# A change to a kernel

A Trainium2 kernel in Tile. Each change is traced through the code before it is run; then its result is given, and at the end why.

## The inputs

From the reference program:

~~~python
D_MODEL = 1024
BATCH = 1
SEQ = 256
DEPTH = 1
MEM_LEN = 256
MEM_HEADS = 4
MEM_HEAD_DIM = D_MODEL // MEM_HEADS
A_HEADS = 8
A_HEAD_DIM = 64
A_WIDTH = A_HEADS * A_HEAD_DIM
MOBA_BLOCK = 256
MOBA_TOPK = 3
B_HEADS = 4
B_QK_DIM = 64
B_V_DIM = 2 * B_QK_DIM
B_QK_WIDTH = B_HEADS * 2 * B_QK_DIM
B_WIDTH = B_HEADS * B_V_DIM
MIX_WIDTH = A_WIDTH + B_WIDTH
IN_WIDTH = 3 * A_WIDTH + 2 * B_QK_WIDTH + B_WIDTH
IN_SPLITS = [A_WIDTH, 2 * A_WIDTH, 3 * A_WIDTH, 3 * A_WIDTH + B_QK_WIDTH, 3 * A_WIDTH + 2 * B_QK_WIDTH]
N_ATT_HEADS = A_HEADS + B_HEADS
REL_BUCKETS = 32
REL_MAX_DIST = 128
D_FF = -(-8 * D_MODEL // (3 * 256)) * 256
Q_BLOCK = 128
EPS = 1e-6
NEG_INF = -1e30
kernel_name = "hybrid_moba_diffattn_parallel_heads"
_drawn_inputs = setup_inputs
def setup_inputs(seed: int = 0) -> dict:
    key = jax.random.key(seed)
    ks = jax.random.split(key, 24)
    f32 = jnp.float32
    def w(k, shape, fan_in):
        return jax.random.normal(k, shape, f32) * (fan_in ** -0.5)
    def gain(k, shape):
        return 1.0 + 0.02 * jax.random.normal(k, shape, f32)
    return {
        "x": jax.random.normal(ks[0], (BATCH, SEQ, D_MODEL), f32),
        "mem": jax.random.normal(ks[1], (BATCH, MEM_LEN, D_MODEL), f32),
        "mix_norm_g": gain(ks[2], (DEPTH, D_MODEL)),
        "w_in": w(ks[3], (DEPTH, D_MODEL, IN_WIDTH), D_MODEL),
        "moba_out_g": gain(ks[4], (DEPTH, A_WIDTH)),
        "diff_lambda": 0.1 * jax.random.normal(ks[5], (DEPTH, 4, B_QK_DIM), f32),
        "diff_subln_g": gain(ks[6], (DEPTH, B_V_DIM)),
        "w_out": w(ks[7], (DEPTH, MIX_WIDTH, D_MODEL), MIX_WIDTH),
        "rel_bias_table": 0.5 * jax.random.normal(ks[8], (REL_BUCKETS, N_ATT_HEADS), f32),
        "cross_norm_g": gain(ks[9], (DEPTH, D_MODEL)),
        "mem_norm_g": gain(ks[10], (DEPTH, D_MODEL)),
        "w_cq": w(ks[11], (DEPTH, D_MODEL, MEM_HEADS * MEM_HEAD_DIM), D_MODEL),
        "w_ck": w(ks[12], (DEPTH, D_MODEL, MEM_HEADS * MEM_HEAD_DIM), D_MODEL),
        "w_cv": w(ks[13], (DEPTH, D_MODEL, MEM_HEADS * MEM_HEAD_DIM), D_MODEL),
        "w_co": w(ks[14], (DEPTH, MEM_HEADS * MEM_HEAD_DIM, D_MODEL), MEM_HEADS * MEM_HEAD_DIM),
        "ffn_norm_g": gain(ks[15], (DEPTH, D_MODEL)),
        "w_gate": w(ks[16], (DEPTH, D_MODEL, D_FF), D_MODEL),
        "w_up": w(ks[17], (DEPTH, D_MODEL, D_FF), D_MODEL),
        "w_down": w(ks[18], (DEPTH, D_FF, D_MODEL), D_FF),
        "final_norm_g": gain(ks[19], (D_MODEL,)),
    }
def setup_inputs(seed=0):
    import zlib
    import numpy as np
    out = dict(_drawn_inputs(seed))
    spreads = {}
    factors = {'moba_out_g': 5.146,
     'diff_subln_g': 5.799,
     'cross_norm_g': 8.0,
     'mem_norm_g': 8.0,
     'ffn_norm_g': 4.955,
     'final_norm_g': 2.853}
    for name, (base, spread) in spreads.items():
        noise = np.random.default_rng([zlib.crc32(name.encode()), seed]).standard_normal(out[name].shape)
        drawn = base * np.exp(spread * noise) if base else spread * noise
        out[name] = __import__('jax').numpy.asarray(drawn.astype(out[name].dtype))
    for name, factor in factors.items():
        out[name] = (out[name] * factor).astype(out[name].dtype)
    return out
~~~

## The kernel

This version passes the check below. Lines that stand in the diff are not repeated here, as marked.

~~~python
import math
from contextlib import ExitStack
import numpy as np
import concourse.bass as bass
import concourse.tile as tile
from concourse import mybir
from concourse.masks import make_identity
from concourse._compat import with_exitstack
FT = mybir.dt.float32
FR = mybir.dt.float32r
AF = mybir.ActivationFunctionType
OP = mybir.AluOpType
AX = mybir.AxisListType
P = 128
D = 1024
S = 256
KT = D // P
FF = 2816
NFF = FF // P
EPS = 1e-6
NEG = -1e30
LAMBDA_INIT = 0.8 - 0.6 * math.exp(0.0)
def rel_buckets():
    n = np.arange(S)
    big = np.maximum(n, 16).astype(np.float32) / np.float32(16)
    large = 16 + (np.log(big) / np.float32(math.log(128 / 16)) * np.float32(16)).astype(np.int32)
    return np.where(n < 16, n, np.minimum(large, 31))
@with_exitstack
def layer(ctx: ExitStack, tc: tile.TileContext, x, mem, mix_norm_g, w_in, moba_out_g, diff_lambda,
          diff_subln_g, w_out, rel_bias_table, cross_norm_g, mem_norm_g, w_cq, w_ck, w_cv, w_co,
          ffn_norm_g, w_gate, w_up, w_down, final_norm_g, out):
    nc = tc.nc
    ctx.enter_context(tc.manual_schedule())
    const = ctx.enter_context(tc.tile_pool(name="const", bufs=1))
    slots = ctx.enter_context(tc.tile_pool(name="slots", bufs=1))
    wpool = ctx.enter_context(tc.tile_pool(name="wpool", bufs=3))
    small = ctx.enter_context(tc.tile_pool(name="small", bufs=3))
    dram = ctx.enter_context(tc.tile_pool(name="dram", bufs=1, space=bass.MemoryType.DRAM))
    ps = ctx.enter_context(tc.tile_pool(name="ps", bufs=1, space=bass.MemoryType.PSUM))
    def slot(i, dt=FR):
        return slots.tile([P, KT, S], dt, name=f"b{i}", tag=f"b{i}")
    def acc(name="acc"):
        return ps.tile([P, 2, 256], FT, name=name, tag="acc", bufs=3)
    def att(name="att"):
        return ps.tile([P, 2, 256], FT, name=name, tag="att", bufs=3)
    def obank(name="ob"):
        return ps.tile([P, 512], FT, name=name, tag="ob", bufs=2)
    chunks = []
    def cols(w, c):
        return w[0, :, c * 256:(c + 1) * 256].rearrange("(k p) c -> p k c", p=P), (KT, 256)
    def rows(w, r, c, nk, nc_):
        return (w[0, r * P:(r + nk) * P, c * nc_:(c + 1) * nc_].rearrange("(k p) c -> p k c", p=P),
                (nk, nc_))
    for base in (0, 6):
        qk = [cols(w_in, base + i) for i in range(4)]
        chunks += [qk[0], qk[2], qk[1], qk[3]]
# ... lines 57 to 70 stand in the diff
            return
        state["dma"] = i + 1
        src, (a, b) = chunks[i]
        t = wpool.tile([P, a, b], FT, name="wr", tag="wr")
        n = a // parts
# ... lines 76 to 139 stand in the diff
    bias = mx.tile([P, 12, 256], FT, name="bias")
    sd = strip_d[:, :, :]
    for q in range(P // NR):
# ... lines 143 to 156 stand in the diff
        r = const.tile([P, n], FT, name=name)
# ... lines 158 to 164 stand in the diff
            nc.tensor.matmul(pr[:, 0, t * P:(t + 1) * P], ones, dg, start=True, stop=True)
        R = const.tile([P, 1, 256], FT, name=name)
        nc.scalar.activation(R[:, 0, :], pr[:, 0, :], AF.Copy)
        return R
    def transposed(src, j, bank):
# ... lines 170 to 177 stand in the diff
            nc.scalar.activation(dH[:, k, :], srcs[:, a, :], AF.Copy, scale=g(gi + k))
            nc.vector.scalar_tensor_tensor(dL[:, k, :], srcs[:, a, :], g(gi + k), dH[:, k, :],
                                           op0=OP.mult, op1=OP.subtract)
# ... lines 181 to 266 stand in the diff
            nc.vector.tensor_tensor_reduce(out=e[:, cs], in0=b[:, cs], in1=bias[:, bh, (1 - t) * P:256],
                                           op0=OP.add, op1=OP.min, scale=-1.0, scalar=3e38,
                                           accum_out=nm[:, t:t + 1])
        for t in range(2):
            cs = slice(t * P, t * P + (t + 1) * P)
# ... lines 272 to 291 stand in the diff
            cs = slice(t * P, t * P + (t + 1) * P)
# ... lines 293 to 364 stand in the diff
            for t in range(2):
                nc.tensor.transpose(bank[:, a, t * P:(t + 1) * P],
                                    on[:, e // 4, t, (e % 4) * P:(e % 4 + 1) * P], ident)
        for a in range(2):
            e = 2 * e2 + a
            gi = g(G_MOBA + e) if e < 4 else g(G_SUB)
# ... lines 371 to 430 stand in the diff
            xs = xT[:, 2 * i:2 * i + 2, :]
            nc.vector.tensor_tensor(xs, o, xs, op=OP.add)
            split_g(dH, dL, i, xs, gi)
# ... lines 434 to 446 stand in the diff
                                 start=a == 0, stop=a == 1)
# ... lines 448 to 469 stand in the diff
            n = 0
            for kt in (2 * hd, 2 * hd + 1):
                for a, k in ((q2[0], KH), (q2[1], KH), (q2[0], KL)):
                    nc.tensor.matmul(b[:, t, :], a[:, kt, t * P:(t + 1) * P], k[:, kt, :],
                                     start=n == 0, stop=n == 5)
                    n += 1
# ... lines 476 to 482 stand in the diff
        rc = small.tile([P, 2], FT, name="rc", tag="rc", bufs=4)
        nc.vector.reciprocal(rc, lc[:, hd, :])
# ... lines 485 to 594 stand in the diff
_OUTS = [((1, 256, 1024), 'float32')]
def kernel(**inputs):
    import numpy as _np
    import concourse.bacc as _bacc
    import concourse.tile as _tile
    from concourse import mybir as _mybir
    from concourse.bass_utils import run_bass_kernel_spmd as _run
    nc = _bacc.Bacc("TRN2", target_bir_lowering=False, num_devices=1)
    arrays, args = {}, []
    for name in _INS:
        a = _np.ascontiguousarray(inputs[name])
        arrays[f"in_{name}_dram"] = a
        args.append(nc.dram_tensor(f"in_{name}_dram", a.shape, _mybir.dt.from_np(a.dtype),
                                   kind="ExternalInput").ap())
    for i, (shape, dtype) in enumerate(_OUTS):
        dt = _mybir.dt.from_np(_np.dtype(dtype))
        args.append(nc.dram_tensor(f"out_{i}_dram", shape, dt, kind="ExternalOutput").ap())
    with _tile.TileContext(nc) as tc:
        layer(tc, *args)
    r = _run(nc, [arrays], core_ids=[0])
    return r.results[0]["out_0_dram"]
~~~

## The check

Each version is built for the chip and then run in the instruction-level simulator with its race detector on. The run must end, and the outputs must be finite and agree with the reference within bounds. A version can fail by a data race, a semaphore race, a deadlock, NaN or inf, wrong values, a read of memory that it has not written, or a refusal by the build. The simulator fills memory that was never written with NaN and refuses most reads of bytes that still belong to an earlier tile. Tile gives a tile its slot at its first write; tiles of one tag take their slots in the order in which the code first writes them, while other ready work may be reordered; a deadlock over slots is found when the kernel is built.

## Change 1, to the kernel above

~~~diff
--- before.py
+++ after.py
@@ -57,14 +57,17 @@
         v0 = 2 if base == 0 else 5
         chunks += [rows(w_in, 0, v0, 4, 512), rows(w_in, 4, v0, 4, 512)]
     chunks += [cols(w_ck, i) for i in range(4)]
-    chunks += [rows(w_cv, 4 * k, c, 4, 512) for c in range(2) for k in range(2)]
-    for w in (w_out, w_cq, w_co):
+    chunks += [rows(w_cv, 4 * k, 0, 4, 512) for k in range(2)]
+    for w in (w_out, w_cq):
         chunks += [cols(w, i) for i in range(4)]
+    chunks += [rows(w_cv, 4 * k, 1, 4, 512) for k in range(2)]
+    chunks += [cols(w_co, i) for i in range(4)]
     for j in range(NFF // 2):
         chunks += [cols(w_gate, j), cols(w_up, j)]
     chunks += [rows(w_down, 2 * j, 0, 2, 1024) for j in range(NFF // 2)]
+    NP = 4
     raws, ready = {}, {}
-    state = {"dma": 0, "split": 0, "use": 0}
+    state = {"dma": 0, "part": 0, "use": 0, "done": 0, "slot": 0, "credit": 0.0}
     def wdma(parts=1):
         i = state["dma"]
         if i >= len(chunks):
@@ -76,64 +79,98 @@
         for q in range(parts):
             nc.sync.dma_start(t[:, q * n:(q + 1) * n, :], src[:, q * n:(q + 1) * n, :])
         raws[i] = t
-    def wsplit(parts=2):
-        i = state["split"]
+    def wpart():
+        i, q = divmod(state["part"], NP)
         if i >= len(chunks):
             return
-        state["split"] = i + 1
-        _, (a, b) = chunks[i]
-        t = raws.pop(i)
-        h = wpool.tile([P, a, b], FR, name="wh", tag="wh")
-        l = wpool.tile([P, a, b], FR, name="wl", tag="wl")
-        n = a // parts
-        for q in range(parts):
-            s = slice(q * n, (q + 1) * n)
-            nc.scalar.activation(h[:, s, :], t[:, s, :], AF.Copy)
-            nc.vector.tensor_tensor(l[:, s, :], t[:, s, :], h[:, s, :], op=OP.subtract)
-        ready[i] = (h, l)
-        wdma()
+        state["part"] += 1
+        a, b = chunks[i][1]
+        if q == 0:
+            ready[i] = (wpool.tile([P, a, b], FR, name="wh", tag="wh"),
+                        wpool.tile([P, a, b], FR, name="wl", tag="wl"))
+        n = a * b // NP
+        t, h, l = (v.rearrange("p a b -> p (a b)")[:, q * n:(q + 1) * n] for v in (raws[i], *ready[i]))
+        nc.scalar.activation(h, t, AF.Copy)
+        nc.vector.tensor_tensor(l, t, h, op=OP.subtract)
+        if q == NP - 1:
+            raws.pop(i)
+            wdma()
+    todo = {}
+    def at(slot, fn, *args):
+        todo.setdefault(max(slot, state["slot"] + 1), []).append((fn, args))
+    def later(n, fn, *args):
+        at(state["slot"] + n, fn, *args)
+    def tick():
+        state["slot"] += 1
+        for fn, args in todo.pop(state["slot"], ()):
+            fn(*args)
+        use = state["use"]
+        lead = state["part"] - NP * use
+        state["credit"] += 1.0 if use == 1 else 0.5 if lead >= 6 else 0.75
+        while state["credit"] >= 1.0:
+            state["credit"] -= 1.0
+            if state["part"] < NP * (state["done"] + 3):
+                wpart()
     def wuse():
         i = state["use"]
         state["use"] = i + 1
-        while state["split"] < min(i + 3, len(chunks)):
-            wsplit()
+        while state["part"] < NP * (i + 1):
+            wpart()
         return ready.pop(i)
+    def run(steps, done=True):
+        for n, (fn, args) in enumerate(steps):
+            fn(*args)
+            if done and n == len(steps) - 1:
+                state["done"] += 1
+            tick()
+    gvA = const.tile([8, P], FT, name="gvA")
+    nc.scalar.dma_start(gvA, mix_norm_g[0].rearrange("(k p) -> k p", p=P))
     xn = slot(0, FT)
-    for t in range(2):
-        nc.sync.dma_start(xn[:, 4 * t:4 * t + 4, :].rearrange("p a b -> p (a b)"),
-                          x[0, t * P:(t + 1) * P, :])
-    wdma(4)
+    xv = xn.rearrange("p a b -> p (a b)").rearrange("p (t c) -> p t c", t=2)
+    xsrc = x[0].rearrange("(t p) c -> p t c", p=P)
+    nc.sync.dma_start(xv[:, :, 0:512], xsrc[:, :, 0:512])
+    src, (wa_, wb_) = chunks[0]
+    w0 = wpool.tile([P, wa_, wb_], FT, name="wr", tag="wr")
+    nc.sync.dma_start(w0[:, 0:2], src[:, 0:2])
+    nc.sync.dma_start(w0[:, 2:4], src[:, 2:4])
+    nc.sync.dma_start(xv[:, :, 512:1024], xsrc[:, :, 512:1024])
+    nc.sync.dma_start(w0[:, 4:8], src[:, 4:8])
+    raws[0] = w0
+    state["dma"] = 1
     wdma(2)
+    wdma()
     memn = slot(3, FT)
+    warm = const.tile([P, 1], FT, name="warm")
+    nc.vector.memset(warm, 0.0)
+    nc.scalar.activation(warm, warm, AF.Exp)
     ident = const.tile([P, P], FT, name="ident")
     make_identity(nc, ident)
     ones = const.tile([P, P], FT, name="ones")
     nc.gpsimd.memset(ones, 1.0)
     mhalf = const.tile([P, 8], FT, name="mhalf")
     nc.gpsimd.memset(mhalf, -0.5)
-    gv = const.tile([37, P], FT, name="gv")
-    r = 0
-    for g in (mix_norm_g, cross_norm_g, mem_norm_g, ffn_norm_g, moba_out_g, diff_subln_g):
-        n = g.shape[1] // P
-        nc.scalar.dma_start(gv[r:r + n, :], g[0].rearrange("(k p) -> k p", p=P))
-        r += n
     tT = const.tile([12, 32], FT, name="tT")
     nc.gpsimd.dma_start(tT, rel_bias_table.rearrange("b h -> h b"))
+    gvB = const.tile([29, P], FT, name="gvB")
+    r = 0
+    for g in (cross_norm_g, mem_norm_g, ffn_norm_g, moba_out_g, diff_subln_g):
+        n = g.shape[1] // P
+        nc.scalar.dma_start(gvB[r:r + n, :], g[0].rearrange("(k p) -> k p", p=P))
+        r += n
     lp = const.tile([P, 4, 64], FT, name="lp")
     nc.gpsimd.dma_start(lp.rearrange("p a b -> p (a b)"),
                         bass.AP(tensor=diff_lambda.tensor, offset=diff_lambda.offset,
                                 ap=[[0, P], [1, 256]]))
     mixer = ExitStack()
     mx = mixer.enter_context(tc.tile_pool(name="mixer", bufs=1))
-    sq = const.tile([P, D], FT, name="sq")
-    strip = sq[0:12, 0:384]
-    nc.vector.memset(strip, NEG)
+    strip = mx.tile([12, 384], FT, name="strip")
+    nc.gpsimd.memset(strip, NEG)
     bk = rel_buckets()
     for b in range(32):
         d = np.nonzero(bk == b)[0]
         if len(d):
             lo, hi = 255 - int(d[-1]), 255 - int(d[0]) + 1
-            nc.vector.tensor_copy(strip[:, lo:hi], tT[:, b:b + 1].to_broadcast([12, hi - lo]))
+            nc.gpsimd.tensor_copy(strip[:, lo:hi], tT[:, b:b + 1].to_broadcast([12, hi - lo]))
     NR = 32
     strip_d = dram.tile([NR, 12, 384], FT, name="strip_d")
     nc.gpsimd.dma_start(strip_d.rearrange("r h c -> h r c"), strip[:, None, :].to_broadcast([12, NR, 384]))
@@ -143,14 +180,18 @@
         nc.gpsimd.dma_start(bias[q * NR:(q + 1) * NR], bass.AP(
             tensor=sd.tensor, offset=sd.offset + 127 - q * NR,
             ap=[[12 * 384 - 1, NR], [384, 12], [1, 256]]))
-    gp = att("gp")
-    nc.tensor.transpose(gp[:, 0, 0:37], gv, ident[:37, :37])
+    sq = const.tile([P, D], FT, name="sq")
     gT = const.tile([P, 37], FT, name="gT")
-    nc.vector.tensor_copy(gT, gp[:, 0, 0:37])
-    nc.vector.tensor_scalar(gT[:, 36:37], gT[:, 36:37], 1.0 - LAMBDA_INIT, None, op0=OP.mult)
     G_MIX, G_CROSS, G_MEM, G_FFN, G_MOBA, G_SUB = 0, 8, 16, 24, 32, 36
     def g(i):
         return gT[:, i:i + 1]
+    def load_g(gv, r, n):
+        gp = acc("gp")
+        nc.tensor.transpose(gp[:, 0, 0:n], gv, ident[:n, :n])
+        nc.vector.tensor_copy(gT[:, r:r + n], gp[:, 0, 0:n])
+    def load_g_rest():
+        load_g(gvB, 8, 29)
+        nc.vector.tensor_scalar(gT[:, 36:37], gT[:, 36:37], 1.0 - LAMBDA_INIT, None, op0=OP.mult)
     def rstd(ssum, n, width, name):
         t = small.tile([P, n], FT, name=name + "v", tag=f"rv{n}")
         nc.vector.tensor_scalar(t, ssum, 1.0 / width, EPS, op0=OP.mult, op1=OP.add)
@@ -158,7 +199,7 @@
         nc.gpsimd.tensor_tensor(r, t, mhalf[:, :n], op=OP.pow)
         return r
     def row_bcast(r2, name):
-        pr = att("pr")
+        pr = obank("pr").rearrange("p (a b) -> p a b", a=2)
         for t in range(2):
             dg = small.tile([P, P], FT, name="dg", tag="dg", bufs=2)
             nc.vector.tensor_scalar(dg, ident, r2[:, t:t + 1], None, op0=OP.mult)
@@ -170,8 +211,7 @@
         for a in range(2):
             for t in range(2):
                 nc.tensor.transpose(bank[:, a, t * P:(t + 1) * P],
-                                    src[:, 4 * t:4 * t + 4, :].rearrange("p a b -> p (a b)")
-                                    [:, (2 * j + a) * P:(2 * j + a + 1) * P], ident)
+                                    src[:, t, (2 * j + a) * P:(2 * j + a + 1) * P], ident)
     def split_g(dH, dL, j, srcs, gi):
         for a in range(2):
             k = 2 * j + a
@@ -181,86 +221,86 @@
     def split(dH, dL, src):
         nc.scalar.activation(dH, src, AF.Copy)
         nc.vector.tensor_tensor(dL, src, dH, op=OP.subtract)
-    def ws(o, w, c, a, kts, start=True, stop=True, group=True):
+    def ws(o, w, a, k, first, last):
         (h, l), (aH, aL) = w, a
-        n = len(kts)
-        for i, k in enumerate(kts):
+        for c in range(2):
             cs = slice(c * P, (c + 1) * P)
             for q, (m, b) in enumerate(((h, aH), (h, aL), (l, aH))):
-                nc.tensor.matmul(o, m[:, k, cs], b[:, k, :],
-                                 start=start and i == 0 and q == 0,
-                                 stop=stop and i == n - 1 and q == 2, skip_group_check=not group)
+                nc.tensor.matmul(o[:, c, :], m[:, k, cs], b[:, k, :], start=first and c == 0 and q == 0,
+                                 stop=last and q == 2, skip_group_check=True)
+    def ws_steps(o, w, a, kts=range(KT)):
+        return [(ws, (o, w, a, k, k == 0, k == KT - 1)) for k in kts]
     def as_(o, a, ka, ts, w, kw, cs, start, stop):
         (aH, aL), (h, l) = a, w
         for q, (m, b) in enumerate(((aH, h), (aL, h), (aH, l))):
             nc.tensor.matmul(o, m[:, ka, ts], b[:, kw, cs], start=start and q == 0,
-                             stop=stop and q == 2)
+                             stop=stop and q == 2, skip_group_check=True)
+    def flat(t):
+        return t.rearrange("p a b -> p (a b)")
     xT = const.tile([P, KT, S], FT, name="xT")
     hH, hL = slot(1), slot(2)
     h = (hH, hL)
-    for j in range(4):
-        bank = (att if j % 2 else acc)()
-        transposed(xn, j, bank)
-        split_g(hH, hL, j, bank, G_MIX)
-        nc.vector.tensor_copy(xT[:, 2 * j:2 * j + 2, :], bank)
-        if j == 0:
-            wsplit(4)
-    ss = const.tile([P, 2], FT, name="ssx")
-    for t in range(2):
-        nc.scalar.activation(sq, xn[:, 4 * t:4 * t + 4, :].rearrange("p a b -> p (a b)"), AF.Square,
-                             accum_out=ss[:, t:t + 1])
-    rx = rstd(ss, 2, D, "rx")
-    wsplit(2)
-    for t in range(2):
-        nc.sync.dma_start(memn[:, 4 * t:4 * t + 4, :].rearrange("p a b -> p (a b)"),
-                          mem[0, t * P:(t + 1) * P, :])
-    ls = const.tile([P, 4], FT, name="ls")
-    for i in range(2):
-        nc.vector.scalar_tensor_tensor(sq[:, :64], lp[:, 2 * i, :], 1.0, lp[:, 2 * i + 1, :], op0=OP.mult,
-                                       op1=OP.mult, accum_out=ls[:, i:i + 1])
-    nc.scalar.activation(ls[:, 2:4], ls[:, 0:2], AF.Exp)
+    xb = {}
+    def x_t(j):
+        xb[j] = att("xb") if j < 3 else obank("xb").rearrange("p (a b) -> p a b", a=2)
+        transposed(xv, j, xb[j])
+        split_g(hH, hL, j, xb[j], G_MIX)
+    def x_keep(j):
+        nc.vector.tensor_copy(xT[:, 2 * j:2 * j + 2, :], xb.pop(j))
+    RX = {}
+    def x_stats():
+        ss = const.tile([P, 2], FT, name="ssx")
+        for t in range(2):
+            nc.scalar.activation(sq, xv[:, t, :], AF.Square, accum_out=ss[:, t:t + 1])
+        RX[1] = rstd(ss, 2, D, "rx")
+    def x_row():
+        RX[0] = row_bcast(RX[1], "RX")
     lam = const.tile([P, 1], FT, name="lam")
-    nc.vector.tensor_sub(lam, ls[:, 2:3], ls[:, 3:4])
-    nc.vector.tensor_scalar(lam, lam, LAMBDA_INIT, None, op0=OP.add)
-    RX = {}
-    def qk_chunk(name, is_q):
-        w = wuse()
-        o = acc()
-        for c in range(2):
-            ws(o[:, c, :], w, c, h, range(KT))
-        if not RX:
-            RX[0] = row_bcast(rx, "RX")
+    def load_lambda():
+        ls = const.tile([P, 4], FT, name="ls")
+        for i in range(2):
+            nc.vector.scalar_tensor_tensor(sq[:, :64], lp[:, 2 * i, :], 1.0, lp[:, 2 * i + 1, :], op0=OP.mult,
+                                           op1=OP.mult, accum_out=ls[:, i:i + 1])
+        nc.scalar.activation(ls[:, 2:4], ls[:, 0:2], AF.Exp)
+        nc.vector.tensor_sub(lam, ls[:, 2:3], ls[:, 3:4])
+        nc.vector.tensor_scalar(lam, lam, LAMBDA_INIT, None, op0=OP.add)
+    def qk_evac(o, name, is_q):
         d = mx.tile([P, 2, 256], FT, name=name, tag="q" if is_q else "k", bufs=2)
         R = RX[0].to_broadcast([P, 2, 256])
         if is_q:
             nc.vector.scalar_tensor_tensor(d, o, 0.125, R, op0=OP.mult, op1=OP.mult)
         else:
             nc.vector.tensor_tensor(d, o, R, op=OP.mult)
-        return d
-    def v_chunk(name):
+        QK[name] = d
+    QK = {}
+    def qk_chunk(name, is_q, delay=1):
+        w = wuse()
+        o = acc()
+        run(ws_steps(o, w, h))
+        later(delay, qk_evac, o, name, is_q)
+    V = slot(7, FT).rearrange("p a b -> p (a b)").rearrange("p (m t c) -> p m t c", m=2, t=2)
+    def as_chunks(a):
         os_ = [acc(), acc()]
         for k4 in range(2):
             w = wuse()
-            for t in range(2):
-                o = os_[t].rearrange("p a b -> p (a b)")
-                for k in range(4):
-                    as_(o, h, 4 * k4 + k, slice(t * P, (t + 1) * P), w, k, slice(0, 512),
-                        k4 == 0 and k == 0, k4 == 1 and k == 3)
-        v = mx.tile([P, 2, 512], FT, name=name, tag="v")
-        for t in range(2):
-            nc.scalar.activation(v[:, t, :], os_[t].rearrange("p a b -> p (a b)"), AF.Copy,
-                                 scale=rx[:, t:t + 1])
-        return v
+            run([(as_, (flat(os_[t]), a, 4 * k4 + k, slice(t * P, (t + 1) * P), w, k, slice(0, 512),
+                        k4 == 0 and k == 0, k4 == 1 and k == 3)) for k in range(4) for t in range(2)])
+        return os_
+    def v_chunk(m):
+        os_ = as_chunks(h)
+        for t in range(2):
+            nc.scalar.activation(V[:, m, t, :], flat(os_[t]), AF.Copy, scale=RX[1][:, t:t + 1])
     lsum = const.tile([P, 16, 2], FT, name="lsum")
     rl = const.tile([P, 16, 2], FT, name="rl")
-    E = {}
-    def logits(i, bh, qT, kT, c, half):
+    E, PT = {}, {}
+    def logits(i, bh, q, k, c, half):
+        qT, kT = QK[q], QK[k]
         rs = slice(half * 64, half * 64 + 64)
-        b = att().rearrange("p a b -> p (a b)")
+        b = flat(att())
         for t in range(2):
             nc.tensor.matmul(b[:, t * P:t * P + (t + 1) * P], qT[rs, c, t * P:(t + 1) * P],
                              kT[rs, c, 0:(t + 1) * P], start=True, stop=True)
-        e = mx.tile([P, 384], FT, name="e", tag="e", bufs=8)
+        e = mx.tile([P, 384], FT, name="e", tag="e", bufs=5)
         nm = small.tile([P, 2], FT, name="nm", tag="nm", bufs=4)
         for t in range(2):
             cs = slice(t * P, t * P + (t + 1) * P)
@@ -272,20 +312,21 @@
             nc.scalar.activation(e[:, cs], e[:, cs], AF.Exp, bias=nm[:, t:t + 1], scale=-1.0,
                                  accum_out=lsum[:, i, t:t + 1])
         E[i] = e
-    def pv(e, v, cs, o, oc):
-        b = att().rearrange("p a b -> p (a b)")
+    def p_t(i):
+        e = E.pop(i)
+        b = flat(att())
         for q in range(3):
             nc.tensor.transpose(b[:, q * P:(q + 1) * P], e[:, q * P:(q + 1) * P], ident)
-        pt = mx.tile([P, 384], FT, name="pt", tag="pt", bufs=2)
-        nc.scalar.activation(pt, b[:, 0:384], AF.Copy)
-        nc.tensor.matmul(o[0][:, oc], pt[:, 0:P], v[:, 0, cs], start=True, stop=True)
-        nc.tensor.matmul(o[1][:, oc], pt[:, P:2 * P], v[:, 0, cs], start=True, stop=False)
-        nc.tensor.matmul(o[1][:, oc], pt[:, 2 * P:3 * P], v[:, 1, cs], start=False, stop=True)
-    def moba_pv(hd, va, o):
-        pv(E.pop(hd), va, slice(hd * 64, hd * 64 + 64), o, slice(hd * 64, hd * 64 + 64))
-    def diff_pv(hd, vb, o):
-        e0, e1 = E.pop(8 + 2 * hd), E.pop(9 + 2 * hd)
+        PT[i] = mx.tile([P, 384], FT, name="pt", tag="pt", bufs=8)
+        nc.scalar.activation(PT[i], b[:, 0:384], AF.Copy)
+    def pv(i, v, o, cs):
+        pt = PT.pop(i)
+        nc.tensor.matmul(o[0][:, cs], pt[:, 0:P], v[:, 0, cs], start=True, stop=True)
+        nc.tensor.matmul(o[1][:, cs], pt[:, P:2 * P], v[:, 0, cs], start=True, stop=False)
+        nc.tensor.matmul(o[1][:, cs], pt[:, 2 * P:3 * P], v[:, 1, cs], start=False, stop=True)
+    def diff_mix(hd):
         i0, i1 = 8 + 2 * hd, 9 + 2 * hd
+        e0, e1 = E[i0], E.pop(i1)
         nc.vector.reciprocal(rl[:, i0:i1 + 1, :], lsum[:, i0:i1 + 1, :])
         nc.vector.tensor_scalar(rl[:, i1, :], rl[:, i1, :], lam, None, op0=OP.mult)
         for t in range(2):
@@ -293,72 +334,37 @@
             nc.vector.tensor_scalar(e1[:, cs], e1[:, cs], rl[:, i1, t:t + 1], None, op0=OP.mult)
             nc.vector.scalar_tensor_tensor(e0[:, cs], e0[:, cs], rl[:, i0, t:t + 1], e1[:, cs],
                                            op0=OP.mult, op1=OP.subtract)
-        pv(e0, vb, slice(hd * P, hd * P + P), o, slice(hd * P, hd * P + P))
-    mixH, mixL = None, None
-    qa, ka = qk_chunk("qa", True), qk_chunk("ka", False)
-    for i in range(4):
-        logits(i, i, qa, ka, i // 2, i % 2)
-    qa, ka = qk_chunk("qa", True), qk_chunk("ka", False)
-    for i in range(4):
-        logits(4 + i, 4 + i, qa, ka, i // 2, i % 2)
-    ssm = const.tile([P, 2], FT, name="ssm")
-    for t in range(2):
-        mt = memn[:, 4 * t:4 * t + 4, :].rearrange("p a b -> p (a b)")
-        nc.scalar.activation(sq, mt, AF.Square, accum_out=ssm[:, t:t + 1])
-    rm = rstd(ssm, 2, D, "rm")
-    for t in range(2):
-        mt = memn[:, 4 * t:4 * t + 4, :].rearrange("p a b -> p (a b)")
-        nc.vector.tensor_scalar(mt, mt, rm[:, t:t + 1], None, op0=OP.mult)
-    va = v_chunk("va")
-    oa = [obank(), obank()]
-    for i in range(4):
-        moba_pv(i, va, oa)
-    mH, mL = slot(4), slot(5)
-    m = (mH, mL)
-    def mem_t(j):
-        bank = att()
-        transposed(memn, j, bank)
-        split_g(mH, mL, j, bank, G_MEM)
-    qb = qk_chunk("qb", True)
-    for i in range(4, 8):
-        moba_pv(i, va, oa)
-    kb = qk_chunk("kb", False)
-    on = mx.tile([P, 2, 2, 512], FT, name="on")
-    nc.vector.reciprocal(rl[:, 0:8, :], lsum[:, 0:8, :])
-    ssa = const.tile([P, 2], FT, name="ssa")
-    for t in range(2):
-        nc.vector.tensor_tensor(on[:, 0, t, :].rearrange("p (h d) -> p h d", d=64),
-                                oa[t].rearrange("p (h d) -> p h d", d=64),
-                                rl[:, 0:8, t:t + 1].to_broadcast([P, 8, 64]), op=OP.mult)
-        nc.scalar.activation(sq[:, :512], on[:, 0, t, :], AF.Square, accum_out=ssa[:, t:t + 1])
-    ra = rstd(ssa, 2, 512, "ra")
-    for i in range(4):
-        logits(8 + i, 8 + i // 2, qb, kb, i // 2, i % 2)
-    for t in range(2):
-        nc.vector.tensor_scalar(on[:, 0, t, :], on[:, 0, t, :], ra[:, t:t + 1], None, op0=OP.mult)
-    qb, kb = qk_chunk("qb", True), qk_chunk("kb", False)
-    for i in range(4):
-        logits(12 + i, 10 + i // 2, qb, kb, i // 2, i % 2)
-    vb = v_chunk("vb")
-    mem_t(0)
-    mem_t(1)
-    ob = [obank(), obank()]
-    diff_pv(0, vb, ob)
-    diff_pv(1, vb, ob)
-    mem_t(2)
-    mem_t(3)
-    KH, KL = slot(0), slot(3)
-    def mem_k(c):
-        w = wuse()
-        o = acc()
-        for q in range(2):
-            ws(o[:, q, :], w, q, m, range(KT))
-        split(KH[:, 2 * c:2 * c + 2, :], KL[:, 2 * c:2 * c + 2, :], o)
-    mem_k(0)
-    diff_pv(2, vb, ob)
-    diff_pv(3, vb, ob)
-    mixH, mixL = slot(1), slot(2)
+    on = slot(6, FT).rearrange("p a b -> p (a b)").rearrange("p (m t c) -> p m t c", m=2, t=2)
+    O = {}
+    def moba_norm():
+        nc.vector.reciprocal(rl[:, 0:8, :], lsum[:, 0:8, :])
+        ssa = const.tile([P, 2], FT, name="ssa")
+        for t in range(2):
+            nc.vector.tensor_tensor(on[:, 0, t, :].rearrange("p (h d) -> p h d", d=64),
+                                    O["a"][t].rearrange("p (h d) -> p h d", d=64),
+                                    rl[:, 0:8, t:t + 1].to_broadcast([P, 8, 64]), op=OP.mult)
+            nc.scalar.activation(sq[:, :512], on[:, 0, t, :], AF.Square, accum_out=ssa[:, t:t + 1])
+        O["ra"] = rstd(ssa, 2, 512, "ra")
+    def moba_scale():
+        for t in range(2):
+            nc.vector.tensor_scalar(on[:, 0, t, :], on[:, 0, t, :], O["ra"][:, t:t + 1], None, op0=OP.mult)
+    def diff_stats():
+        ssb = const.tile([P, 2, 4], FT, name="ssb")
+        for t in range(2):
+            for hd in range(4):
+                nc.scalar.activation(sq[:, :P], O["b"][t][:, hd * P:(hd + 1) * P], AF.Square,
+                                     accum_out=ssb[:, t, hd:hd + 1])
+        O["rb"] = rstd(ssb.rearrange("p a b -> p (a b)"), 8, P, "rb")
+    def diff_scale():
+        for t in range(2):
+            nc.vector.tensor_tensor(on[:, 1, t, :].rearrange("p (h d) -> p h d", d=P),
+                                    O["b"][t].rearrange("p (h d) -> p h d", d=P),
+                                    O["rb"][:, 4 * t:4 * t + 4, None].to_broadcast([P, 4, P]), op=OP.mult)
+    M = {}
     def mix_t(e2):
+        if "mix" not in M:
+            M["mix"] = (slot(1), slot(2))
+        mixH, mixL = M["mix"]
         bank = att()
         for a in range(2):
             e = 2 * e2 + a
@@ -371,60 +377,109 @@
             nc.scalar.activation(mixH[:, e, :], bank[:, a, :], AF.Copy, scale=gi)
             nc.vector.scalar_tensor_tensor(mixL[:, e, :], bank[:, a, :], gi, mixH[:, e, :],
                                            op0=OP.mult, op1=OP.subtract)
-    mem_k(1)
-    ssb = const.tile([P, 2, 4], FT, name="ssb")
+    memv = flat(memn).rearrange("p (t c) -> p t c", t=2)
+    def mem_load():
+        nc.sync.dma_start(memv, mem[0].rearrange("(t p) c -> p t c", p=P))
+    def mem_stats():
+        ssm = const.tile([P, 2], FT, name="ssm")
+        for t in range(2):
+            nc.scalar.activation(sq, memv[:, t, :], AF.Square, accum_out=ssm[:, t:t + 1])
+        M["r"] = rstd(ssm, 2, D, "rm")
+    def mem_scale(t):
+        nc.vector.tensor_scalar(memv[:, t, :], memv[:, t, :], M["r"][:, t:t + 1], None, op0=OP.mult)
+    m = (slot(4), slot(5))
+    def mem_t(j):
+        bank = att()
+        transposed(memv, j, bank)
+        split_g(*m, j, bank, G_MEM)
+    for j in range(4):
+        at(8 + j, x_keep, j)
+    at(4, x_stats)
+    at(7, x_row)
+    at(13, load_g_rest)
+    at(14, load_lambda)
+    at(16, mem_load)
+    for c in range(2):
+        for i in range(4):
+            at(18 + 16 * c + i, logits, 4 * c + i, 4 * c + i, f"qa{c}", f"ka{c}", i // 2, i % 2)
+            at(23 + 16 * c + i, p_t, 4 * c + i)
+    at(43, mem_stats)
     for t in range(2):
-        for hd in range(4):
-            nc.scalar.activation(sq[:, :P], ob[t][:, hd * P:(hd + 1) * P], AF.Square,
-                                 accum_out=ssb[:, t, hd:hd + 1])
-    rb = rstd(ssb.rearrange("p a b -> p (a b)"), 8, P, "rb")
-    mix_t(0)
-    mix_t(1)
-    for t in range(2):
-        nc.vector.tensor_tensor(on[:, 1, t, :].rearrange("p (h d) -> p h d", d=P),
-                                ob[t].rearrange("p (h d) -> p h d", d=P),
-                                rb[:, 4 * t:4 * t + 4, None].to_broadcast([P, 4, P]), op=OP.mult)
-    mem_k(2)
-    mix_t(2)
-    mem_k(3)
-    mix_t(3)
+        at(46 + t, mem_scale, t)
+    def heads(key):
+        O[key] = [obank("oh"), obank("oh")]
+    at(49, heads, "a")
+    for i in range(8):
+        at(50 + i, lambda i: pv(i, V[:, 0], O["a"], slice(i * 64, i * 64 + 64)), i)
+    at(59, moba_norm)
+    for j in range(4):
+        at(60 + j, mem_t, j)
+    at(64, moba_scale)
+    for c in range(2):
+        for i in range(4):
+            at(66 + 16 * c + i, logits, 8 + 4 * c + i, 8 + 2 * c + i // 2, f"qb{c}", f"kb{c}", i // 2, i % 2)
+        for i in range(2):
+            hd = 2 * c + i
+            at(69 + 16 * c + 2 * i, diff_mix, hd)
+            at(72 + 16 * c + 2 * i, p_t, 8 + 2 * hd)
+    at(97, heads, "b")
+    for hd in range(4):
+        at(98 + hd, lambda hd: pv(8 + 2 * hd, V[:, 1], O["b"], slice(hd * P, hd * P + P)), hd)
+    at(103, diff_stats)
+    at(106, diff_scale)
+    for j in range(4):
+        at(107 + 2 * j, mix_t, j)
+    load_g(gvA, 0, 8)
+    x_t(0)
+    wpart()
+    x_t(1)
+    wpart()
+    at(1, x_t, 2)
+    at(2, x_t, 3)
+    qk_chunk("qa0", True, 3)
+    qk_chunk("ka0", False)
+    qk_chunk("qa1", True)
+    qk_chunk("ka1", False)
+    v_chunk(0)
+    qk_chunk("qb0", True)
+    qk_chunk("kb0", False)
+    qk_chunk("qb1", True)
+    qk_chunk("kb1", False)
+    v_chunk(1)
+    KH, KL = slot(0), slot(3)
+    for c in range(4):
+        w = wuse()
+        o = acc()
+        run(ws_steps(o, w, m))
+        split(KH[:, 2 * c:2 * c + 2, :], KL[:, 2 * c:2 * c + 2, :], o)
     mixer.close()
     late = ctx.enter_context(tc.tile_pool(name="late", bufs=1))
+    cross = ExitStack()
+    cx = cross.enter_context(tc.tile_pool(name="cross", bufs=1))
+    def cross_ops():
+        return tuple(cx.tile([P, KT, S], FR, name="c" + n, tag="c" + n) for n in "HL")
     gfin = late.tile([P, D], FT, name="gfin")
     nc.gpsimd.dma_start(gfin, bass.AP(tensor=final_norm_g.tensor, offset=final_norm_g.offset,
                                       ap=[[0, P], [1, D]]))
-    VH, VL = slot(6), slot(7)
-    VHv = VH.rearrange("p k s -> p (k s)").rearrange("p (t c) -> p t c", t=2)
-    VLv = VL.rearrange("p k s -> p (k s)").rearrange("p (t c) -> p t c", t=2)
+    VH, VL = (flat(slot(i)).rearrange("p (t c) -> p t c", t=2) for i in (6, 7))
     def mem_v(c):
-        os_ = [acc(), acc()]
-        for k4 in range(2):
-            w = wuse()
-            for t in range(2):
-                o = os_[t].rearrange("p a b -> p (a b)")
-                for k in range(4):
-                    as_(o, m, 4 * k4 + k, slice(t * P, (t + 1) * P), w, k, slice(0, 512),
-                        k4 == 0 and k == 0, k4 == 1 and k == 3)
-        for t in range(2):
-            split(VHv[:, t, c * 512:(c + 1) * 512], VLv[:, t, c * 512:(c + 1) * 512],
-                  os_[t].rearrange("p a b -> p (a b)"))
+        os_ = as_chunks(m)
+        for t in range(2):
+            split(VH[:, t, c * 512:(c + 1) * 512], VL[:, t, c * 512:(c + 1) * 512], flat(os_[t]))
     mem_v(0)
-    mem_v(1)
-    def pair(a, evac, late_kts):
+    def pair(a, evac, late_kts=(6, 7)):
         w0, w1 = wuse(), wuse()
         o = [acc(), acc()]
         early = [k for k in range(KT) if k not in late_kts]
-        for kts, st, sp in ((early, True, False), (late_kts, False, True)):
+        for kts in (early, late_kts):
             for i, w in enumerate((w0, w1)):
-                for c in range(2):
-                    ws(o[i][:, c, :], w, c, a, kts, start=st and c == 0, stop=sp, group=False)
-        for i in range(2):
-            evac(i, o[i])
+                run(ws_steps(o[i], w, a, kts), done=kts is late_kts)
+                if kts is late_kts:
+                    evac(i, o[i])
     def single(a, evac, i):
         w = wuse()
         o = acc()
-        for c in range(2):
-            ws(o[:, c, :], w, c, a, range(KT))
+        run(ws_steps(o, w, a))
         evac(i, o)
     def residual(sqacc, dH, dL, gi):
         def evac(i, o):
@@ -434,13 +489,12 @@
             s2 = late.tile([P, 2, 256], FT, name="s2", tag="s2", bufs=2)
             nc.scalar.activation(s2, xs, AF.Square)
             if i == 0:
-                nc.vector.tensor_copy(sqacc, s2)
+                nc.gpsimd.tensor_copy(sqacc, s2)
             else:
-                nc.vector.tensor_tensor(sqacc, sqacc, s2, op=OP.add)
+                nc.gpsimd.tensor_tensor(sqacc, sqacc, s2, op=OP.add)
         return evac
     def token_rstd(sqacc, name):
         b = att()
-        n = 0
         for t in range(2):
             for a in range(2):
                 nc.tensor.matmul(b[:, 0, 2 * t:2 * t + 2], sqacc[:, a, t * P:(t + 1) * P], ones[:, 0:2],
@@ -448,22 +502,20 @@
         c = small.tile([P, 2], FT, name="tr", tag="tr", bufs=2)
         nc.vector.tensor_copy(c, b[:, 0, 0:4:2])
         return rstd(c, 2, D, name)
-    mix = (mixH, mixL)
-    h2 = (slot(4), slot(5))
+    h2 = cross_ops()
     sqa = const.tile([P, 2, 256], FT, name="sqa")
     ev = residual(sqa, *h2, G_CROSS)
-    pair(mix, ev, [6, 7])
-    for i in (2, 3):
-        single(mix, ev, i)
+    for i in range(4):
+        single(M["mix"], ev, i)
     q2 = (slot(1), slot(2))
     def q_evac(i, o):
         split(q2[0][:, 2 * i:2 * i + 2, :], q2[1][:, 2 * i:2 * i + 2, :], o)
-    pair(h2, q_evac, [6, 7])
-    r1 = token_rstd(sqa, "r1")
     r1s = const.tile([P, 2], FT, name="r1s")
-    nc.vector.tensor_scalar(r1s, r1, 1.0 / 16.0, None, op0=OP.mult)
+    def cross_rstd():
+        r1 = token_rstd(sqa, "r1")
+        nc.vector.tensor_scalar(r1s, r1, 1.0 / 16.0, None, op0=OP.mult)
     lc = const.tile([P, 4, 2], FT, name="lc")
-    PC = {}
+    PC, PS = {}, {}
     def cross_logits(hd):
         b = att()
         for t in range(2):
@@ -476,7 +528,7 @@
         nm = small.tile([P, 2], FT, name="nmc", tag="nmc", bufs=4)
         nc.vector.tensor_reduce(nm, b, axis=AX.X, op=OP.max, negate=True)
         nc.vector.tensor_tensor(nm, nm, r1s, op=OP.mult)
-        e = late.tile([P, 2, 256], FT, name="ec", tag="ec", bufs=4)
+        e = cx.tile([P, 2, 256], FT, name="ec", tag="ec", bufs=3)
         for t in range(2):
             nc.scalar.activation(e[:, t, :], b[:, t, :], AF.Exp, bias=nm[:, t:t + 1],
                                  scale=r1s[:, t:t + 1], accum_out=lc[:, hd, t:t + 1])
@@ -485,110 +537,132 @@
         for t in range(2):
             nc.vector.tensor_scalar(e[:, t, :], e[:, t, :], rc[:, t:t + 1], None, op0=OP.mult)
         PC[hd] = e
-    oT = (slot(4), slot(5))
-    def cross_pv(hd):
+    def cross_t(hd):
         e = PC.pop(hd)
         b = att()
         for mt in range(2):
             for t in range(2):
                 nc.tensor.transpose(b[:, mt, t * P:(t + 1) * P], e[:, t, mt * P:(mt + 1) * P], ident)
-        pH = late.tile([P, 2, 256], FR, name="pH", tag="pH", bufs=2)
-        pL = late.tile([P, 2, 256], FR, name="pL", tag="pL", bufs=2)
-        split(pH, pL, b)
+        PS[hd] = (cx.tile([P, 2, 256], FR, name="pH", tag="pH", bufs=3),
+                  cx.tile([P, 2, 256], FR, name="pL", tag="pL", bufs=3))
+        split(*PS[hd], b)
+    oT = []
+    def cross_pv(hd):
+        if not oT:
+            oT.extend(cross_ops())
+        pH, pL = PS.pop(hd)
         o = obank("oc").rearrange("p (a b) -> p a b", a=2)
         for dv in range(2):
             cs = slice(hd * 256 + dv * P, hd * 256 + (dv + 1) * P)
             n = 0
             for mt in range(2):
-                for v, p_ in ((VHv, pH), (VHv, pL), (VLv, pH)):
+                for v, p_ in ((VH, pH), (VH, pL), (VL, pH)):
                     nc.tensor.matmul(o[:, dv, :], v[:, mt, cs], p_[:, mt, :], start=n == 0, stop=n == 5)
                     n += 1
         split(oT[0][:, 2 * hd:2 * hd + 2, :], oT[1][:, 2 * hd:2 * hd + 2, :], o)
-    cross_logits(0)
-    cross_logits(1)
-    for i in (2, 3):
-        single(h2, q_evac, i)
-    cross_pv(0)
-    cross_logits(2)
-    cross_logits(3)
-    cross_pv(1)
-    cross_pv(2)
-    cross_pv(3)
+    later(7, cross_rstd)
+    pair(h2, q_evac)
+    later(2, cross_logits, 0)
+    later(4, cross_logits, 1)
+    single(h2, q_evac, 2)
+    later(1, cross_t, 0)
+    later(2, cross_logits, 2)
+    later(4, cross_t, 1)
+    single(h2, q_evac, 3)
+    later(1, cross_t, 2)
+    later(3, cross_logits, 3)
+    later(5, cross_pv, 0)
+    later(7, cross_pv, 1)
+    later(10, cross_t, 3)
+    mem_v(1)
     h3 = (slot(1), slot(2))
     sqb = const.tile([P, 2, 256], FT, name="sqb")
     ev = residual(sqb, *h3, G_FFN)
-    pair(oT, ev, [6, 7])
+    later(3, cross_pv, 2)
+    later(5, cross_pv, 3)
+    pair(oT, ev)
     for i in (2, 3):
         single(oT, ev, i)
+    cross.close()
+    ff = ctx.enter_context(tc.tile_pool(name="ff", bufs=1))
     aHs = [slot(3), slot(4), slot(6)]
-    aLs = [slot(5), slot(7), late.tile([P, 6, S], FR, name="aL")]
+    aLs = [slot(5), slot(7), ff.tile([P, 6, S], FR, name="aL")]
     def act(j):
         k = 2 * j % KT
         return aHs[2 * j // KT][:, k:k + 2, :], aLs[2 * j // KT][:, k:k + 2, :]
     R2 = {}
     def glu(j, og, ou):
         R = R2[0].to_broadcast([P, 2, 256])
-        t1 = late.tile([P, 2, 256], FT, name="t1", tag="t1", bufs=2)
-        sg = late.tile([P, 2, 256], FT, name="sg", tag="sg", bufs=2)
-        ag = late.tile([P, 2, 256], FT, name="ag", tag="ag", bufs=2)
+        t1 = ff.tile([P, 2, 256], FT, name="t1", tag="t1", bufs=2)
+        sg = ff.tile([P, 2, 256], FT, name="sg", tag="sg", bufs=2)
+        ag = ff.tile([P, 2, 256], FT, name="ag", tag="ag", bufs=2)
         nc.vector.tensor_tensor(t1, og, R, op=OP.mult)
         nc.scalar.activation(sg, t1, AF.Silu)
         nc.vector.tensor_tensor(sg, sg, R, op=OP.mult)
         nc.vector.tensor_tensor(ag, ou, sg, op=OP.mult)
         split(*act(j), ag)
+    def ffn_rstd():
+        R2[1] = token_rstd(sqb, "r2")
+    def ffn_row():
+        R2[0] = row_bcast(R2[1], "R2")
+    x2n = slot(0, FT)
+    x2v = flat(x2n).rearrange("p (t c) -> p t c", t=2)
+    def x2_t(i):
+        b = obank("xb")
+        for q in range(4):
+            t, k = divmod(i * 4 + q, KT)
+            nc.tensor.transpose(b[:, q * P:(q + 1) * P], xT[:, k, t * P:(t + 1) * P], ident)
+        nc.scalar.activation(flat(x2n)[:, i * 512:(i + 1) * 512], b, AF.Copy)
+    later(7, ffn_rstd)
+    later(11, ffn_row)
     box = []
-    pair(h3, lambda i, o: box.append(o), [6, 7])
-    r2 = token_rstd(sqb, "r2")
-    R2[0] = row_bcast(r2, "R2")
+    pair(h3, lambda i, o: box.append(o))
     glu(0, *box)
-    x2n = slot(0, FT)
     for j in range(1, NFF // 2):
         og, ou = acc(), att()
+        if j <= 4:
+            later(5, x2_t, j - 1)
         for o in (og, ou):
             w = wuse()
-            for c in range(2):
-                ws(o[:, c, :], w, c, h3, range(KT))
-        if j <= 4:
-            b = obank("xb")
-            for q in range(4):
-                t, k = divmod((j - 1) * 4 + q, KT)
-                nc.tensor.transpose(b[:, q * P:(q + 1) * P], xT[:, k, t * P:(t + 1) * P], ident)
-            nc.scalar.activation(x2n.rearrange("p a b -> p (a b)")[:, (j - 1) * 512:j * 512], b, AF.Copy)
+            run(ws_steps(o, w, h3))
         glu(j, og, ou)
     ys = [[acc("y"), acc("y")], [att("y"), att("y")]]
     nd = NFF // 2
-    x2v = x2n.rearrange("p a b -> p (a b)").rearrange("p (t c) -> p t c", t=2)
-    ssf = const.tile([P, 4], FT, name="ssf")
-    def down(w, j, t, c):
-        o = ys[t][c].rearrange("p a b -> p (a b)")
-        for k in range(2):
-            as_(o, act(j), k, slice(t * P, (t + 1) * P), w, k, slice(c * 512, (c + 1) * 512),
+    ssf = const.tile([P, 6], FT, name="ssf")
+    def down(w, j, t, lo, n, ks=range(2)):
+        o = flat(ys[t][lo // 512])[:, lo % 512:lo % 512 + n]
+        for k in ks:
+            as_(o, act(j), k, slice(t * P, (t + 1) * P), w, k, slice(lo, lo + n),
                 j == 0 and k == 0, j == nd - 1 and k == 1)
-    def fin_a(t, c):
-        xs = x2v[:, t, c * 512:(c + 1) * 512]
-        nc.vector.tensor_tensor(xs, ys[t][c].rearrange("p a b -> p (a b)"), xs, op=OP.add)
-        nc.scalar.activation(sq[:, :512], xs, AF.Square, accum_out=ssf[:, 2 * t + c:2 * t + c + 1])
-    def fin_b(t):
+    def fin_sum(t, i, lo, n):
+        xs = x2v[:, t, lo:lo + n]
+        nc.vector.tensor_tensor(xs, flat(ys[t][lo // 512])[:, lo % 512:lo % 512 + n], xs, op=OP.add)
+        nc.scalar.activation(sq[:, :n], xs, AF.Square, accum_out=ssf[:, 3 * t + i:3 * t + i + 1])
+        nc.vector.tensor_tensor(xs, xs, gfin[:, lo:lo + n], op=OP.mult)
+    def fin_out(t, n):
         s1 = small.tile([P, 1], FT, name="sf", tag="sf", bufs=2)
-        nc.vector.tensor_tensor(s1, ssf[:, 2 * t:2 * t + 1], ssf[:, 2 * t + 1:2 * t + 2], op=OP.add)
+        nc.vector.tensor_reduce(s1, ssf[:, 3 * t:3 * t + n], axis=AX.X, op=OP.add)
         rf = rstd(s1, 1, D, f"rf{t}")
         for c in range(2):
-            cs = slice(c * 512, (c + 1) * 512)
-            xs = x2v[:, t, cs]
-            nc.vector.scalar_tensor_tensor(xs, xs, rf, gfin[:, cs], op0=OP.mult, op1=OP.mult)
-            (nc.sync if c == 0 else nc.scalar).dma_start(out[0, t * P:(t + 1) * P, cs], xs)
+            xs = x2v[:, t, c * 512:(c + 1) * 512]
+            if c == 0:
+                nc.vector.tensor_scalar(xs, xs, rf, None, op0=OP.mult)
+                nc.sync.dma_start(out[0, t * P:(t + 1) * P, 0:512], xs)
+            else:
+                nc.scalar.activation(xs, xs, AF.Copy, scale=rf)
+                nc.scalar.dma_start(out[0, t * P:(t + 1) * P, 512:1024], xs)
     for j in range(nd - 2):
         w = wuse()
-        for t in range(2):
-            for c in range(2):
-                down(w, j, t, c)
+        run([(down, (w, j, t, c * 512, 512, [k])) for k in range(2) for t in range(2) for c in range(2)])
     wa, wb = wuse(), wuse()
-    for t in range(2):
-        for c in range(2):
-            down(wa, nd - 2, t, c)
-            down(wb, nd - 1, t, c)
-            fin_a(t, c)
-        fin_b(t)
+    for t, pieces in enumerate((((0, 512), (512, 512)), ((0, 512), (512, 256), (768, 256)))):
+        for i, (lo, n) in enumerate(pieces):
+            down(wa, nd - 2, t, lo, n)
+            tick()
+            down(wb, nd - 1, t, lo, n)
+            tick()
+            fin_sum(t, i, lo, n)
+        fin_out(t, len(pieces))
 _INS = ['x', 'mem', 'mix_norm_g', 'w_in', 'moba_out_g', 'diff_lambda', 'diff_subln_g', 'w_out',
         'rel_bias_table', 'cross_norm_g', 'mem_norm_g', 'w_cq', 'w_ck', 'w_cv', 'w_co', 'ffn_norm_g',
         'w_gate', 'w_up', 'w_down', 'final_norm_g']
~~~

### Trace

1. Hunks in diff order.
- Chunk list: `w_cv` is halved around `w_out`, `w_cq`. State gains `part`, `done`, `slot`, `credit`.
- `wsplit` becomes `wpart`, with quarter chunks on tags `wr`, `wh`, `wl`. `at`/`later`/`tick`/`run` place work between matmul steps.
- Input loads: `xv`, hand-written `w0`, `warm`, `gvA`/`gvB`, and `strip` in the mixer pool on gpsimd.
- `load_g` uses `acc`; `row_bcast` and `xb[3]` use `ob`.
- `ws`/`as_` become one-k steps; `V` takes tag b7 and `on` takes b6.
- Attention: `e` bufs 5, `pt` bufs 8, placed at fixed slots.
- `m` (b4, b5), `mix` (b1, b2), pools `late`, `cross`, `ff`; `h2`/`oT` share cH, cL.
- Cross attention: `ec`, `pH`, `pL` bufs 3; `mem_v(1)` moves later.
- FFN, down projection and output: `x2_t`, `fin_sum` with three pieces for t=1, `ssf` width 6.

2. Does chunk order match use? The list is 4 qk, 2 v, 4 qk, 2 v, 4 ck, 2 cv, 4 out, 4 cq, 2 cv, 4 co, 22 gate/up, 11 down: 65. Calls run qk×4, `v_chunk(0)`, qk×4, `v_chunk(1)`, four K chunks, `mem_v(0)`, four `single`, `pair`+2 `single`, `mem_v(1)`, `pair`+2, then 2+20, then 9+2. They match.

3. Can the weight slots deadlock? `if state["part"] < NP * (state["done"] + 3)` lets chunks done..done+2 exist, three tiles for three slots. `done` rises after the last matmul step of a chunk is emitted and before its `tick()`. First trips: `w0` and two `wdma` load 0, 1, 2; two `wpart` calls, then `wuse` finishes chunk 0 and issues chunk 3 after chunk 0's last read. Ticks 1..8 add parts 4..11, up to the bound 12. `wuse` needs at most done+2 chunks, in `pair`. At the end `wpart` returns on `i >= len(chunks)`, and the credit loop still subtracts, so it ends. For `raws[i]`, DMAs lead by three. Each part is 2048/4 = 512 columns in all three shapes.

4. First slots: `load_g(gvA, 0, 8)` writes gT 0..7 before `x_t(0)`, `x_t(1)`. `x_t(2)` runs in tick 1, `x_t(3)` in tick 2; steps k=4 and k=6 come after ticks 4 and 6. `x_stats` 4, `x_row` 7, and qa0 is evacuated at 8+3 = 11, after RX[0] exists. `x_keep` runs at 8..11. The `ob` tag holds xb[3] and `pr`: two slots. The `acc` order is gpA, qa0, ka0, gpB at 13 reusing gpA's slot, long read.

5. Attention slots. Steps: qa0 1-8, ka0 9-16, qa1 17-24, ka1 25-32, v0 33-48, qb0 49-56, kb0 57-64, qb1 65-72, kb1 73-80, v1 81-96. Evacuations land at 11, 17, 25, 33, 57, 65, 73, 81. Logits start at 18, 34, 66, 82, each one slot after its k. Is any evacuation late? No.
`e`: each group has four live. Logits 8..11 at 66..69; `diff_mix(0)` at 69 reads E[8], E[9]; `diff_mix(1)` at 71, after E[11]. Five slots suffice. `pt`: 0..7 are written at 23..42 and consumed at 50..57; the next is at 72. Eight live fit eight.
V[:,0] is written after slot 48, read from 50; V[:,1] after 96, read from 98. Heads "a" is read at 59, before heads "b" is written at 98.

6. Memory branch: `mem_load` 16, stats 43, scale 46-47, `mem_t` 60-63, first matmul on `m` at 97. `load_g_rest` at 13 supplies the G_MEM columns; gvB rows sum 8+8+8+4+1 = 29, columns 8..36. `memn` (b3) has its last read at 63; KL's first write is after 104. xn (b0) is done by 4, KH after 104.

7. Tags b1, b2: h read until 96, mix written from 107, read until 176; q2 written from 190, read until 211; h3 written after 238. b6: `on` last read at 113, VH written after 144. b7: V last read at 101. Every reuse follows the earlier tile's last access in code order.

8. Accumulation flags. `start=first and c == 0 and q == 0` is set once per bank. The Trainium skill's PSUM page says such a start clears the bits of the whole 2 KiB bank, and a later matmul without it overwrites where the bit is clear. So c=1 at k=0 overwrites, and later k accumulate. No second start lands in the bank. `as_` starts once per full-width bank. Steps interleaved by ticks write other tiles, hence other banks.

9. Cross attention. Singles use 145-176. `cross_rstd` at 183 follows the last `ev`. Pair 177-192, then logits 0 and 1 at 194, 196; `single` ends 200, t0 201, logits2 202, t1 204; `single` ends 208, t2 209, logits3 211, pv0 213, pv1 215, t3 218; `mem_v(1)` 209-224. `ec`: at most two or three live. `pH`: t0..t2, and t3 at 218 after pv0 at 213. Does pv0 read unwritten V? Heads 0, 1 use columns 0..511, filled by `mem_v(0)`.
pv2 is at 227, pv3 at 229, after `mem_v(1)`. `pair(oT)` reads k=4 before tick 229, after pv2; k=6,7 follow twelve early steps. oT's first write at 213 comes after h2's last read at 208, with one slot per cH/cL tag. This is the tightest place, and it holds.

10. Pool closing: mixer closes at 128, last mixer use by 113. Cross closes at 256, last cross use about 240. `late` is opened before `cross`, so closing is last-in first-out. Space: mixer 1.5+12+4+4+7.5+12 = 41 KiB against 47 before; late+cross 8+16+6+12 = 42, late+ff 8+18 = 26. Const grows under 1 KiB. The peak falls.

11. Engines: gpsimd gets `strip` and `sqacc`, both SBUF. `s2` is SBUF too. Nothing gives it PSUM. `strip` lies in partitions 0..11, one Q7 core. `warm` is memset before Exp. sq is written before it is read anywhere.

12. FFN: `ffn_rstd` 263, `ffn_row` 267, `glu(0)` after 272. `att()` for `ou` is called eight ticks before its first write, but `ou` takes its slot only at that write; `x2_t`, placed between, uses `ob`, and order by tag holds. x2n (b0) follows KH's last read at 211. Down: ys takes two `acc`, two `att`, after glu's last reads in code order.

13. Final pieces: for t=1, (512,256) and (768,256) share a bank. Reading the first half while PE fills the second could collide, but Tile orders same-bank accesses of two engines in a tensor. No start is issued there, as j is 9, 10. `ssf` uses columns 0:2 and 3:6, all written before the reduce. y·gfin·rf equals the former product, and the square is taken before the gfin multiply.

14. No fault was met. The riskiest access is `cross_pv` writing oT over h2 and `pair(oT)` reading head 2; `later(3, cross_pv, 2)` places that write at 227, before the read at step 229. Residual doubt lies in builder checks and interleaved group flags. The forecast is a pass.

Verdict before the run: it passes the check (chance of passing: 85 in 100).

### Result

The version passed the check.

## Why change 1 passed

A near version deadlocked:

~~~text
DeadlockException: Deadlock detected!
Tile wh_2805 (needed by I-2807, InstActivation from kernel.py::93) is waiting for a slot of tag 'wh' (without tag= or offset=, a tile's tag is its name) of pool 'wpool' (bufs=3); all of that tag's slots are held by wh_2613, wh_2688, wh_2763.
Tile wr_2865 (needed by I-2866, InstDMACopy from kernel.py::80) is waiting for a slot of tag 'wr' (without tag= or offset=, a tile's tag is its name) of pool 'wpool' (bufs=3); all of that tag's slots are held by wr_2653, wr_2728, wr_2797.
If the tiles on a line above must be live at the same time, raise bufs= for their tag or give some of them another tag.
  line 684, in kernel: with _tile.TileContext(nc) as tc:
~~~

From that version to this one:

~~~diff
--- before.py
+++ after.py
@@ -68,5 +68,5 @@
     NP = 4
     raws, ready = {}, {}
-    state = {"dma": 0, "part": 0, "use": 0, "slot": 0, "credit": 0.0}
+    state = {"dma": 0, "part": 0, "use": 0, "done": 0, "slot": 0, "credit": 0.0}
     def wdma(parts=1):
         i = state["dma"]
@@ -110,5 +110,5 @@
         while state["credit"] >= 1.0:
             state["credit"] -= 1.0
-            if state["part"] < NP * (use + 2):
+            if state["part"] < NP * (state["done"] + 3):
                 wpart()
     def wuse():
@@ -118,7 +118,9 @@
             wpart()
         return ready.pop(i)
-    def run(steps):
-        for fn, args in steps:
+    def run(steps, done=True):
+        for n, (fn, args) in enumerate(steps):
             fn(*args)
+            if done and n == len(steps) - 1:
+                state["done"] += 1
             tick()
     gvA = const.tile([8, P], FT, name="gvA")
@@ -233,5 +235,5 @@
         for q, (m, b) in enumerate(((aH, h), (aL, h), (aH, l))):
             nc.tensor.matmul(o, m[:, ka, ts], b[:, kw, cs], start=start and q == 0,
-                             stop=stop and q == 2)
+                             stop=stop and q == 2, skip_group_check=True)
     def flat(t):
         return t.rearrange("p a b -> p (a b)")
@@ -472,5 +474,5 @@
         for kts in (early, late_kts):
             for i, w in enumerate((w0, w1)):
-                run(ws_steps(o[i], w, a, kts))
+                run(ws_steps(o[i], w, a, kts), done=kts is late_kts)
                 if kts is late_kts:
                     evac(i, o[i])
~~~

The tightest place is `pair`, which holds two weight chunks at once. For chunks i and i+1 both `wuse` calls come first. Chunk i is last read in the late loop, after twelve early steps.

The near version allowed a part while `state["part"] < NP * (use + 2)`. Inside `pair`, `use` is already i+2, so chunks up to i+3 could be split. Chunks i to i+3 are four `wh` tiles on a tag with `bufs=3`. The message shows this shape: `wh_2805`, needed by an activation, waits while three tiles hold all slots. The oldest holder, likely the first chunk of `pair(h3)`, is freed only by its late matmuls, and ahead of these TensorE's fixed order has the `row_bcast` matmuls of `ffn_row`, which need `dg`, placed on VectorE behind the blocked split. The waiting `wr_2865` is likely a consequence, since its raw slots are freed by splits behind the blocked one.

The passing code tests `NP * (state["done"] + 3)`. `done` stays at i through the early steps, because `run(..., done=kts is late_kts)` does not count them. It rises only once a chunk's last reading step is emitted, so chunk i+3 first becomes eligible when chunk i needs nothing more. Outside `pair` the old bound also gave three chunks. The slot limit comes from the code and the message. The `skip_group_check` edit is not tied to this message.

The trace in hindsight. The forecast was right. Step 3 decided it: `done` rises after a chunk's last step, three tiles fit three slots, and `pair` needs at most done+2 chunks.

Step 9 is loose, not false, in "at most two or three live" for `ec`. The placed order 194, 196, 201, 202, 204, 209, 211 keeps at most two.

Step 10 is false in "last cross use about 240". `single(oT, ev, i)` reads `oT`, a cross tile, through step 256; `cross.close()` still follows it.

The result settles the doubt about builder checks and interleaved group flags for this build and simulator; it settles nothing about a chip.

To carry over. When weight prefetch runs ahead inside a fixed order, count live tiles from the chunk whose last reader is already emitted, not from the last chunk fetched, and check the place that holds two chunks at once against `bufs`.
